# A change to a kernel

A Trainium2 kernel in Tile for eight cores. Each change is traced through the code before it is run; then its result is given, and at the end why.

## The inputs

From the reference program:

~~~python
D_MODEL = 1024
BATCH = 1
SEQ = 512
DEPTH = 1
EPS = 1e-6
ROPE_THETA = 10000.0
NEG_INF = -1e30
SWA_HEADS = 8
SWA_KV_HEADS = 2
SWA_GROUP = SWA_HEADS // SWA_KV_HEADS
SWA_HEAD_DIM = 64
SWA_WINDOW = 128
SWA_BLOCK = 128
MLA_HEADS = 8
MLA_Q_RANK = 256
MLA_KV_RANK = 128
MLA_NOPE_DIM = 64
MLA_ROPE_DIM = 32
MLA_V_DIM = 64
MLA_QK_DIM = MLA_NOPE_DIM + MLA_ROPE_DIM
MLA_Q_BLOCK = 128
SWA_WIDTH = SWA_HEADS * SWA_HEAD_DIM
MLA_WIDTH = MLA_HEADS * MLA_V_DIM
MIX_WIDTH = SWA_WIDTH + MLA_WIDTH
IN_SIZES = (SWA_HEADS * SWA_HEAD_DIM,
            SWA_KV_HEADS * SWA_HEAD_DIM,
            SWA_KV_HEADS * SWA_HEAD_DIM,
            MLA_Q_RANK,
            MLA_KV_RANK,
            MLA_ROPE_DIM)
IN_WIDTH = int(sum(IN_SIZES))
IN_SPLITS = tuple(int(v) for v in np.cumsum(IN_SIZES)[:-1])
PEER_HEADS = 8
PEER_N_KEYS = 128
PEER_EXPERTS = PEER_N_KEYS * PEER_N_KEYS
PEER_QUERY_DIM = 256
PEER_HALF_DIM = PEER_QUERY_DIM // 2
PEER_TOPK = 16
PEER_TOKEN_BLOCK = 128
def setup_float32(seed: int = 0) -> dict:
    key = jax.random.key(0)
    ks = jax.random.split(key, 20)
    f32 = jnp.float32
    nrm = lambda k, shape, s: jax.random.normal(k, shape, f32) * s
    L, D = DEPTH, D_MODEL
    return {
        "x": nrm(ks[0], (BATCH, SEQ, D), 1.0),
        "c": nrm(ks[1], (BATCH, D), 1.0),
        "w_ada": nrm(ks[2], (L, D, N_MOD * D), D ** -0.5),
        "b_ada": nrm(ks[3], (L, N_MOD * D), 0.01),
        "w_in": nrm(ks[4], (L, D, IN_WIDTH), D ** -0.5),
        "swa_sink": nrm(ks[5], (L, SWA_HEADS), 0.5),
        "mla_q_norm": 1.0 + nrm(ks[6], (L, MLA_Q_RANK), 0.02),
        "w_mla_q_up": nrm(ks[7], (L, MLA_Q_RANK, MLA_HEADS * MLA_QK_DIM), MLA_Q_RANK ** -0.5),
        "mla_kv_norm": 1.0 + nrm(ks[8], (L, MLA_KV_RANK), 0.02),
        "w_mla_kv_up": nrm(ks[9], (L, MLA_KV_RANK, MLA_HEADS * (MLA_NOPE_DIM + MLA_V_DIM)), MLA_KV_RANK ** -0.5),
        "out_norm_swa": 1.0 + nrm(ks[10], (L, SWA_WIDTH), 0.02),
        "out_norm_mla": 1.0 + nrm(ks[11], (L, MLA_WIDTH), 0.02),
        "w_out": nrm(ks[12], (L, MIX_WIDTH, D), MIX_WIDTH ** -0.5),
        "w_peer_query": nrm(ks[13], (L, D, PEER_HEADS * PEER_QUERY_DIM), D ** -0.5),
        "peer_sub_keys": nrm(ks[14], (L, PEER_HEADS, 2, PEER_N_KEYS, PEER_HALF_DIM), PEER_HALF_DIM ** -0.5),
        "peer_expert_u": nrm(ks[15], (L, PEER_EXPERTS, D), D ** -0.5),
        "peer_expert_v": nrm(ks[16], (L, PEER_EXPERTS, D), PEER_HEADS ** -0.5),
        "final_norm": 1.0 + nrm(ks[17], (D,), 0.02),
    }
def setup_float32(seed=0):
    import zlib
    import numpy as np
    out = dict(_drawn_inputs(seed))
    spreads = {}
    factors = {'b_ada': 2.931,
     'swa_sink': 8.0,
     'mla_q_norm': 8.0,
     'mla_kv_norm': 4.85,
     'out_norm_swa': 68.386,
     'out_norm_mla': 72.682,
     'final_norm': 24.993,
     'w_peer_query': 4.53,
     'peer_sub_keys': 4.682,
     'peer_expert_u': 5.101,
     'peer_expert_v': 4.53}
    for name, (base, spread) in spreads.items():
        noise = np.random.default_rng([zlib.crc32(name.encode()), seed]).standard_normal(out[name].shape)
        drawn = base * np.exp(spread * noise) if base else spread * noise
        out[name] = __import__('jax').numpy.asarray(drawn.astype(out[name].dtype))
    for name, factor in factors.items():
        out[name] = (out[name] * factor).astype(out[name].dtype)
    return out
def setup_inputs():
    return {k: jnp.asarray(v).astype(jnp.bfloat16) for k, v in setup_float32(0).items()}
~~~

## The kernel

This version passes the check below. Parts that the changes do not touch are left out, as marked.

~~~python
import ml_dtypes
import numpy as np
import concourse.bass as bass
import concourse.tile as tile
from concourse import mybir
F32, F16, BF16, U32 = mybir.dt.float32, mybir.dt.float16, mybir.dt.bfloat16, mybir.dt.uint32
ACT = mybir.ActivationFunctionType
OP = mybir.AluOpType
AX = mybir.AxisListType
GROUPS = [list(range(8))]
EPS = 1e-6
def input_shard_spec():
    cores = ("core_a", "core_b", "hbm")
    return {
        "w_ada": (None, None, cores),
        "b_ada": (None, cores),
        "swa_sink": (None, cores),
        "w_mla_q_up": (None, None, cores),
        "w_mla_kv_up": (None, None, cores),
        "w_peer_query": (None, None, cores),
        "peer_sub_keys": (None, cores, None, None, None),
        "peer_expert_u": (None, cores, None),
        "peer_expert_v": (None, cores, None),
    }
def rope(seq, dim):
    inv = 1.0 / (10000.0 ** (np.arange(0, dim, 2, dtype=np.float32) / dim))
    ang = np.arange(seq, dtype=np.float32)[None, :] * inv[:, None]
    return np.cos(ang).astype(np.float32), np.sin(ang).astype(np.float32)
def constants():
    p = np.arange(128)
    c, s = rope(512, 64)
    swa_cos, swa_sin = np.tile(c, (4, 1)), np.tile(s, (4, 1))
    c, s = rope(512, 32)
    mla = np.concatenate([np.ones((64, 512), np.float32), c, c, s, s], 0)
    lo = np.where(p[None, :] >= p[:, None], 0.0, -1e30)
    hi = np.where(p[None, :] <= p[:, None], 0.0, -1e30)
    half = (p[:, None] // 64 == p[None, :] // 64).astype(np.float32)
    d = p % 64
    rot = np.where(p[None, :] == p[:, None] + np.where(d < 32, 32, -32)[:, None], np.where(d < 32, 1.0, -1.0)[:, None], 0)
    sel = (p[:, None] % 16 == np.arange(16)[None, :]).astype(np.float32)
    return dict(
        rope=np.concatenate([swa_cos, swa_sin, mla], 1).astype(np.float16),
        f32=np.eye(128, dtype=np.float32),
        b16=np.concatenate([np.eye(128), lo, hi, half], 1).astype(ml_dtypes.bfloat16),
        f16=np.concatenate([np.eye(128), sel, np.tile(np.arange(16), (128, 1)), rot], 1).astype(np.float16),
    )
def kernel(tc, ins, outs):
# ... lines 48 to 50 left out
    K = {k: nc.inline_tensor(v, name="table_" + k) for k, v in constants().items()}
    def exchange(dst, src, kind, pattern, stream=None):
        with tc.collective(replica_groups=GROUPS, shared_outs=[dst], sems=1, stream=stream) as cc:
            (recv,) = cc.sems
            inc = cc.remote_dma_broadcast_einops(dst, src, remote_sem=recv, **{kind: pattern})
            cc.wait_inc(recv, inc, acquire=[dst])
    def rstd(out_ap, sum_ap, n):
        p = out_ap.shape[0]
        nc.scalar.activation(out_ap, sum_ap, ACT.Ln, bias=epsc[0:p, :], scale=1.0 / n)
        nc.scalar.activation(out_ap, out_ap, ACT.Exp, scale=-0.5)
    with tc.sbuf_pool(name="const", bufs=1) as cp, tc.psum_pool(name="ps", bufs=6) as pp, tc.psum_pool(
        name="pt", bufs=2
    ) as ptp, tc.sbuf_pool(name="stage", bufs=8) as sp:
        uT = cp.tile([128, 8, 2048], BF16, name="uT")
        wq = cp.tile([128, 8, 256], BF16, name="wq")
        keysT = cp.tile([128, 2, 128], BF16, name="keysT")
        ident = cp.tile([128, 128], F32, name="ident")
        cb = cp.tile([128, 512], BF16, name="cb")
        cf = cp.tile([128, 288], F16, name="cf")
        onesb = cp.tile([128, 128], BF16, name="onesb")
        iotaC = cp.tile([128, 128, 16], F16, name="iotaC")
        mod = cp.tile([128, 6, 8], F32, name="mod")
        x2T = cp.tile([128, 8, 64], F16, name="x2T")
        fn_b = cp.tile([16, 1024], BF16, name="fn_b")
        gf = cp.tile([128, 1024], F32, name="gf")
        epsc = cp.tile([128, 1], F32, name="epsc")
        nc.vector.memset(epsc[:], EPS)
        identb, maskb, halfb = cb[:, 0:128], cb[:, 128:384], cb[:, 384:512]
        ident16, sel16, iota16, rot16 = cf[:, 0:128], cf[:, 128:144], cf[:, 144:160], cf[:, 160:288]
        h2T = [cp.tile([128, 8, 32], F16, name=f"h2T{g}") for g in range(2)]
        modall = cp.tile([48, 128], F32, name="modall")
        latall = cp.tile([128, 8, 256], F16, name="latall")
        oalls = [cp.tile([128, 8, 32], F16, name=f"oall{g}") for g in range(2)]
        h2all = [cp.tile([128, 8, 256], F16, name=f"h2all{g}") for g in range(2)]
        recvs = [cp.tile([128, 3, 32], F16, name=f"recv{g}") for g in range(2)]
        grs = [cp.tile([128, 8, 16, 32], F16, name=f"gr{g}") for g in range(2)]
        prs = [cp.tile([128, 512], F16, name=f"pr{n}") for n in range(3)]
        yalls = [cp.tile([128, 1024], BF16, name=f"yall{n}") for n in range(2)]
        def after(tile_elem, event_elem):
            nc.vector.tensor_copy(tile_elem, event_elem)
        with tc.sbuf_pool(name="early", bufs=1) as ep:
            x = ep.tile([128, 4, 1024], BF16, name="x")
            wt = [ep.tile([128, 4, 896], BF16, name=f"wt{q}") for q in range(2)]
            xn = ep.tile([128, 4, 1024], F16, name="xn")
            ropet = ep.tile([128, 3, 512], F16, name="ropet")
            rows = ep.tile([19, 128], BF16, name="rows")
            bada = ep.tile([6, 128], BF16, name="bada")
            xo = ep.tile([64, 1024], BF16, name="xo")
            wqup = ep.tile([128, 2, 128], BF16, name="wqup")
            wkv = ep.tile([128, 128], BF16, name="wkv")
            sink = ep.tile([128, 1], BF16, name="sink")
            w_out = ep.tile([128, 8, 1024], BF16, name="w_out")
            wa = [sp.tile([128, 2, 768], BF16, name="stage") for _ in range(4)]
# ... lines 104 to 119 left out
            def load_w_in(q):
                nc.sync.dma_start(
                    out=wt[q][:, :, 192:864],
                    in_=w_in[512 * q : 512 * q + 512, 512:1184].rearrange("(k p) n -> p k n", p=128),
                )
                nc.sync.dma_start(
                    out=wt[q][:, :, 0:64],
                    in_=w_in[512 * q : 512 * q + 512, bass.ds(pid * 64, 64)].rearrange("(k p) n -> p k n", p=128),
                )
# ... lines 129 to 131 left out
            rowf = ep.tile([19, 128], F32, name="rowf")
            nc.vector.tensor_copy(rowf[:], rows[:])
            cols_p = pp.tile([128, 512], F32, name="ps")
            nc.tensor.transpose(cols_p[:, 0:19], rowf[:], ident[0:19, 0:19])
            cols = ep.tile([128, 19], F32, name="cols")
            nc.vector.tensor_copy(cols[:], cols_p[:, 0:19])
            cact = ep.tile([128, 8], F16, name="cact")
            sg = ep.tile([128, 8], F32, name="sg")
# ... lines 140 to 144 left out
            mod_p = pp.tile([128, 512], F32, name="ps")
# ... lines 146 to 155 left out
            modc = ep.tile([128, 6], F32, name="modc")
            nc.vector.tensor_copy(modc[:], mod_p[:, 0:6])
            modr_p = pp.tile([128, 512], F32, name="ps")
            nc.tensor.transpose(modr_p[0:6, 0:128], modc[:], ident[:])
            modr = ep.tile([6, 128], F32, name="modr")
# ... lines 161 to 168 left out
            for t in range(4):
                nc.sync.dma_start(
                    out=xo[16 * t : 16 * t + 16, :], in_=ins["x"][0, bass.ds(pid * 16 + 128 * t, 16), :]
                )
            exchange(modall[:], modr[:], "repeat", "R p f -> S (R p) f")
            modt_p = pp.tile([128, 512], F32, name="ps")
            nc.tensor.transpose(modt_p[:, 0:48], modall[:], ident[0:48, 0:48])
            nc.vector.tensor_copy(mod[:].rearrange("p a b -> p (a b)"), modt_p[:, 0:48])
            sc1 = ep.tile([128, 8], F32, name="sc1")
            nc.vector.tensor_scalar(sc1[:], mod[:, 1, :], 1.0, None, OP.add)
            sc2 = ep.tile([128, 8], F32, name="sc2")
            nc.vector.tensor_scalar(sc2[:], mod[:, 4, :], 1.0, None, OP.add)
            ss = ep.tile([128, 4], F32, name="ss")
            rs = ep.tile([128, 4], F32, name="rs")
# ... lines 183 to 191 left out
            hT = ep.tile([128, 8, 512], F16, name="x")
            xt_p = [pp.tile([128, 2, 512], F16, name="ps") for _ in range(4)]
# ... lines 194 to 223 left out
            hTo = ep.tile([128, 8, 4, 16], F16, name="hTo")
# ... lines 225 to 227 left out
            lat_p = pp.tile([128, 4, 64], F32, name="ps")
# ... lines 229 to 237 left out
            latsq = ep.tile([128, 3, 64], BF16, name="latsq")
            latg = ep.tile([128, 3, 64], F16, name="latg")
            latr = ep.tile([128, 2, 64], F32, name="latr")
            lats = ep.tile([128, 4, 64], F16, name="lats")
# ... lines 242 to 247 left out
            qks = ep.tile([128, 6, 512], F16, name="xn")
            kT, qT, kvn, rot = (qks[:, a, :] for a in range(4))
            qTa, kTa = qks[0:64, 4, :], qks[0:64, 5, :]
            pq = pp.tile([128, 512], F32, name="ps")
            def proj_qk(ks):
                for k in ks:
                    nc.tensor.matmul(
                        pq[:], lhsT=wt[k // 4][:, k % 4, 0:128], rhs=hT[:, k, :], start=(k == 0), stop=(k == 7)
                    )
            proj_qk(range(3))
            pl = pp.tile([128, 2, 64], F32, name="ps")
# ... lines 259 to 272 left out
            def load_u(q, event):
                raw = sp.tile([128, 2, 1024], BF16, name="stage")
                if event is not None:
                    after(raw[0:1, 0, 0:1], event)
                nc.sync.dma_start(
                    out=raw[:],
                    in_=ins["peer_expert_u"][0, 256 * q : 256 * q + 256, :].rearrange("(e p) d -> p e d", p=128),
                )
                raws.append(raw)
            def load_keys(event):
                after(wq[0:1, 0, 0:1], event)
                nc.sync.dma_start(out=wq[:], in_=ins["w_peer_query"][0].rearrange("(k p) n -> p k n", p=128))
                nc.sync.dma_start(out=keys[:], in_=ins["peer_sub_keys"][0, 0].rearrange("a n d -> n a d"))
            keys = ep.tile([128, 2, 128], BF16, name="keys")
# ... lines 287 to 298 left out
            def transpose_u(n):
                et, h = n // 2, n % 2
                p = ptp.tile([128, 4, 128], BF16, name="pt")
                for k in range(4):
                    nc.tensor.transpose(
                        p[:, k, :], raws[et // 2][:, et % 2, 512 * h + 128 * k : 512 * h + 128 * k + 128], identb
                    )
                dst = uT[:, 4 * h : 4 * h + 4, 128 * et : 128 * et + 128]
                if h:
                    nc.scalar.copy(dst, p[:])
                else:
                    nc.vector.tensor_copy(dst, p[:])
            fill = iter(range(32))
            def fillers(n):
                for _ in range(n):
                    transpose_u(next(fill))
            qk = ep.tile([128, 512], F16, name="tmp", bufs=3)
            nc.scalar.copy(qk[:], pq[:])
            ra = ep.tile([128, 512], F16, name="tmp", bufs=3)
            nc.vector.tensor_tensor(ra[:], qk[:], ropet[:, 0, :], OP.mult)
            p = pp.tile([128, 512], F32, name="ps")
            nc.tensor.matmul(p[:], lhsT=rot16, rhs=qk[:], start=True, stop=True)
            rb = ep.tile([128, 512], F16, name="tmp", bufs=3)
# ... lines 322 to 324 left out
            vA = ep.tile([128, 4, 64], F16, name="vA")
            p = pp.tile([128, 512], F32, name="ps")
# ... lines 327 to 336 left out
            sinkf = ep.tile([128, 2], F32, name="sinkf")
# ... lines 338 to 340 left out
            vB = ep.tile([128, 4, 64], F16, name="vB")
            class Half:
                pass
            def begin(g):
                h = Half()
                h.g = g
                h.stat = ep.tile([128, 12, 2], F32, name="stat", bufs=2)
                h.PB = ep.tile([128, 2, 512], F16, name="PB", bufs=2)
                h.PBT = ep.tile([128, 4, 256], F16, name="PBT", bufs=2)
                h.PA = ep.tile([128, 2, 384], F16, name="PA", bufs=2)
                h.PAT = ep.tile([128, 2, 384], F16, name="PAT", bufs=2)
                h.oT = ep.tile([128, 8, 2, 16], F16, name="oT", bufs=2)
                h.spans = []
                for i in range(2):
                    n = 2 * g + i
                    lo, hi = max(0, n - 1), min(4, n + 2)
                    h.spans.append((lo, (hi - lo) * 128))
                return h
            def scores_a(h):
                h.sA = []
                for i in range(2):
                    n = 2 * h.g + i
                    lo, w = h.spans[i]
                    p = pp.tile([128, 512], F32, name="ps")
                    nc.tensor.matmul(
                        p[:, 0:w],
                        lhsT=qTa[:, 128 * n : 128 * n + 128],
                        rhs=kTa[:, 128 * lo : 128 * lo + w],
                        start=True,
                        stop=False,
                        skip_group_check=True,
                    )
                    masks = ([(0, 0)] if n > 0 else []) + ([(w - 128, 128)] if n < 3 else [])
                    for m, (col, mk) in enumerate(masks):
                        nc.tensor.matmul(
                            p[:, col : col + 128],
                            lhsT=identb,
                            rhs=maskb[:, mk : mk + 128],
                            start=False,
                            stop=(m == len(masks) - 1),
                            skip_group_check=True,
                        )
                    h.sA.append(p)
            def softmax_a(h):
                for i in range(2):
                    m, nm, z, rz, es = (h.stat[:, a, i : i + 1] for a in range(4, 9))
                    p, w = h.sA[i], h.spans[i][1]
                    nc.vector.reduce_max(m, p[:, 0:w], AX.X)
                    nc.vector.tensor_scalar(nm, m, sinkf[:, 1:2], -0.125, OP.max, OP.mult)
                    nc.scalar.activation(h.PA[:, i, 0:w], p[:, 0:w], ACT.Exp, bias=nm, scale=0.125, accum_out=z)
                    nc.scalar.activation(es, sinkf[:, 0:1], ACT.Exp, bias=nm)
            def scale_a(h):
                nc.vector.tensor_tensor(h.stat[:, 6, :], h.stat[:, 6, :], h.stat[:, 8, :], OP.add)
                nc.vector.reciprocal(h.stat[:, 7, :], h.stat[:, 6, :])
                for i in range(2):
                    w = h.spans[i][1]
                    nc.vector.tensor_scalar(
                        h.PA[:, i, 0:w], h.PA[:, i, 0:w], h.stat[:, 7, i : i + 1], None, OP.mult
                    )
            def turn_a(h):
                p = pp.tile([128, 2, 384], F16, name="ps")
                for i in range(2):
                    w = h.spans[i][1]
                    for j in range(w // 128):
                        nc.tensor.transpose(
                            p[:, i, 128 * j : 128 * j + 128], h.PA[:, i, 128 * j : 128 * j + 128], ident16
                        )
                for i in range(2):
                    w = h.spans[i][1]
                    nc.vector.tensor_copy(h.PAT[:, i, 0:w], p[:, i, 0:w])
            tok = lambda a: a.rearrange("p (t s f) -> p s t f", t=2, s=8)
            def out_a(h):
                oa = pp.tile([128, 512], F32, name="ps")
                for i in range(2):
                    lo, w = h.spans[i]
                    for j in range(w // 128):
                        nc.tensor.matmul(
                            oa[0:64, 128 * i : 128 * i + 128],
                            lhsT=vA[:, lo + j, :],
                            rhs=h.PAT[:, i, 128 * j : 128 * j + 128],
                            start=(j == 0),
                            stop=(j == w // 128 - 1),
                        )
                nc.scalar.copy(h.oT[0:64], tok(oa[0:64, 0:256]))
            def scores_b(h):
                h.sB = []
                for i in range(2):
                    t = 2 * h.g + i
                    p = pp.tile([128, 512], F32, name="ps")
                    nc.tensor.matmul(
                        p[:], lhsT=qT[0:96, 128 * t : 128 * t + 128], rhs=kT[0:96, :], start=True, stop=True
                    )
                    h.sB.append(p)
            def softmax_b(h):
                for i in range(2):
                    m, nm, z = (h.stat[:, a, i : i + 1] for a in range(3))
                    p = h.sB[i]
                    nc.vector.reduce_max(m, p[:], AX.X)
                    nc.vector.tensor_scalar(nm, m, -scB, None, OP.mult)
                    nc.scalar.activation(h.PB[:, i, :], p[:], ACT.Exp, bias=nm, scale=scB, accum_out=z)
            def scale_b(h):
                for i in range(2):
                    nc.vector.reciprocal(h.stat[:, 3, i : i + 1], h.stat[:, 2, i : i + 1])
                    nc.vector.tensor_scalar(h.PB[:, i, :], h.PB[:, i, :], h.stat[:, 3, i : i + 1], None, OP.mult)
            def turn_b(h):
                p = pp.tile([128, 4, 256], F16, name="ps")
                for i in range(2):
                    for j in range(4):
                        nc.tensor.transpose(
                            p[:, j, 128 * i : 128 * i + 128], h.PB[:, i, 128 * j : 128 * j + 128], ident16
                        )
                nc.scalar.copy(h.PBT[:, 0:2, :], p[:, 0:2, :])
                nc.vector.tensor_copy(h.PBT[:, 2:4, :], p[:, 2:4, :])
            def out_b(h):
                ob = pp.tile([128, 512], F32, name="ps")
                for j in range(4):
                    nc.tensor.matmul(
                        ob[64:128, 0:256], lhsT=vB[:, j, :], rhs=h.PBT[:, j, :], start=(j == 0), stop=(j == 3)
                    )
                nc.vector.tensor_copy(h.oT[64:128], tok(ob[64:128, 0:256]))
                exchange(
                    oalls[h.g][:], h.oT[:].rearrange("p s t f -> p s (t f)"), "rearrange", "R P S F -> S P R F",
                    stream="heads",
                )
            bc = lambda a: a.unsqueeze(2).to_broadcast([128, 8, 32])
            bm = lambda a: a.unsqueeze(1).to_broadcast([128, 8, 32])
            def mix(h):
                oall = oalls[h.g]
                og = ep.tile([128, 8, 32], F16, name="og", bufs=2)
                osq = ep.tile([128, 8, 32], BF16, name="osq", bufs=2)
                nc.scalar.activation(osq[:], oall[:], ACT.Square)
                nc.vector.tensor_tensor(og[:], oall[:], bc(gmix), OP.mult)
                p = pp.tile([128, 512], F32, name="ps")
                for r in range(8):
                    nc.tensor.matmul(p[:, 0:32], lhsT=halfb, rhs=osq[:, r, :], start=(r == 0), stop=(r == 7))
                mr = ep.tile([128, 32], F32, name="mr", bufs=2)
                rstd(mr[:], p[:, 0:32], 512)
                h.og, h.mr = og, mr
            def mix_end(h):
                h.mixT = ep.tile([128, 8, 32], F16, name="mixT", bufs=2)
                nc.vector.tensor_tensor(h.mixT[:], h.og[:], bm(h.mr[:]), OP.mult)
            def residual(h):
                xg = x2T[:, :, 32 * h.g : 32 * h.g + 32]
                xf = ep.tile([128, 8, 32], F32, name="xf", bufs=2)
                xp = pp.tile([128, 8, 32], F32, name="ps")
                for n in range(8):
                    for r in range(8):
                        nc.tensor.matmul(
                            xp[:, n, :],
                            lhsT=w_out[:, r, 128 * n : 128 * n + 128],
                            rhs=h.mixT[:, r, :],
                            start=(r == 0),
                            stop=(r == 7),
                        )
                nc.vector.tensor_tensor(xf[:], xp[:], bc(mod[:, 2, :]), OP.mult)
                nc.vector.tensor_tensor(xg, xf[:], xoT[:, :, 32 * h.g : 32 * h.g + 32], OP.add)
            def second_norm(h):
                xg = x2T[:, :, 32 * h.g : 32 * h.g + 32]
                xsq = ep.tile([128, 8, 32], BF16, name="xsq", bufs=2)
                nc.scalar.activation(xsq[:], xg, ACT.Square)
                x2s = ep.tile([128, 8, 32], F32, name="x2s", bufs=2)
                nc.vector.tensor_tensor(x2s[:], xg, bc(sc2[:]), OP.mult)
                p = pp.tile([128, 512], F32, name="ps")
                for n in range(8):
                    nc.tensor.matmul(p[:, 0:32], lhsT=onesb[:], rhs=xsq[:, n, :], start=(n == 0), stop=(n == 7))
                r2 = ep.tile([128, 32], F32, name="r2", bufs=2)
                rstd(r2[:], p[:, 0:32], 1024)
                nc.vector.tensor_tensor(x2s[:], x2s[:], bm(r2[:]), OP.mult)
                nc.vector.tensor_tensor(h2T[h.g][:], x2s[:], bc(mod[:, 3, :]), OP.add)
                exchange(
                    h2all[h.g][:],
                    h2T[h.g][:].rearrange("p a b -> p (a b)"),
                    "repeat",
                    "R p f -> S p R f",
                    stream="h2",
                )
            h0, h1 = begin(0), begin(1)
            scores_a(h0)
            t4 = lambda a: a.rearrange("p (t r f) -> p t r f", t=4, r=8)
            nc.scalar.copy(t4(kvn), lat[:, 0])
            p = pp.tile([128, 512], F32, name="ps")
            for a in range(2):
                nc.tensor.matmul(t4(p[:]), lhsT=wqup[:, a, :], rhs=lat[:, 1 + a], start=(a == 0), stop=(a == 1))
            nc.vector.tensor_tensor(t4(rot[64:128, :]), lat[64:128, 3], t4(ropet[64:128, 2, :]), OP.mult)
            nc.vector.tensor_tensor(kT[64:96, :], rot[64:96, :], rot[96:128, :], OP.add)
            nc.vector.tensor_tensor(qT, p[:], ropet[:, 2, :], OP.mult)
            nc.vector.tensor_tensor(qT[64:96, :], qT[64:96, :], qT[96:128, :], OP.add)
            p = pp.tile([128, 512], F32, name="ps")
# ... lines 529 to 532 left out
            p = pp.tile([128, 512], F32, name="ps")
# ... lines 534 to 552 left out
            xoT = ep.tile([128, 8, 64], BF16, name="xoT")
            xo_p = ptp.tile([128, 8, 64], BF16, name="pt")
# ... lines 555 to 557 left out
            mix(h0)
            softmax_b(h1)
            mix_end(h0)
            scale_a(h1)
            scale_b(h1)
            residual(h0)
            turn_a(h1)
            second_norm(h0)
            sent = h2T[0][0:1, 0, 0:1]
            load_u(5, sent)
            load_u(6, None)
            load_u(7, None)
            turn_b(h1)
            out_a(h1)
            out_b(h1)
            p = ptp.tile([128, 4, 128], BF16, name="pt")
            for a in range(2):
                nc.tensor.transpose(p[:, a, :], keys[:, a, :], identb)
            nc.scalar.copy(keysT[:], p[:, 0:2, :])
            fillers(8)
            mix(h1)
            mix_end(h1)
            residual(h1)
            second_norm(h1)
            order.__exit__(None, None, None)
            gf16 = ep.tile([128, 8], F16, name="gf16")
            nc.vector.tensor_copy(gf16[:], mod[:, 5, :])
            for b in range(2):
                p = ptp.tile([128, 512], F32, name="pt")
                for a in range(4):
                    nc.tensor.matmul(
                        p[:, 128 * a : 128 * a + 128],
                        lhsT=gf16[:, 4 * b + a : 4 * b + a + 1].to_broadcast([128, 128]),
                        rhs=ident16,
                        start=True,
                        stop=True,
                    )
                nc.scalar.copy(gf[:, 512 * b : 512 * b + 512], p[:])
            nc.gpsimd.tensor_copy(
                iotaC[:, 0:16, :], iota16.unsqueeze(2).to_broadcast([128, 16, 16])
            )
            for b in range(1, 8):
                nc.gpsimd.tensor_scalar(iotaC[:, 16 * b : 16 * b + 16, :], iotaC[:, 0:16, :], 16.0 * b, None, OP.add)
            nc.sync.dma_start(out=fn_b[:], in_=ins["final_norm"][:].unsqueeze(0).to_broadcast([16, 1024]))
        with tc.sbuf_pool(name="late", bufs=1, reuse_waits="tile") as lp:
            def top16(vals, idx, src, tmp):
                nc.vector.max(vals[:, 0:8], src)
                nc.vector.match_replace(tmp, vals[:, 0:8], src, -3e38)
                nc.vector.max(vals[:, 8:16], tmp)
                nc.vector.max_index(idx[:, 0:8], vals[:, 0:8], src)
                nc.vector.max_index(idx[:, 8:16], vals[:, 8:16], tmp)
            def retrieve(g, h2v):
                qh = lp.tile([128, 2, 256], F16, name="qh", bufs=2)
                for a in range(2):
                    p = pp.tile([128, 512], F32, name="ps")
                    for k in range(8):
                        nc.tensor.matmul(
                            p[:, 0:256],
                            lhsT=wq[:, k, 128 * a : 128 * a + 128],
                            rhs=h2v[:, :, k, :],
                            start=(k == 0),
                            stop=(k == 7),
                        )
                    nc.scalar.copy(
                        qh[:, a, :].rearrange("p (t s f) -> p t s f", t=2, s=8),
                        p[:, 0:256].rearrange("p (s t f) -> p t s f", t=2, s=8),
                    )
                p = pp.tile([128, 4, 128], F32, name="ps")
                for a in range(2):
                    for t in range(2):
                        nc.tensor.matmul(
                            p[:, 2 * a + t, :],
                            lhsT=qh[:, a, 128 * t : 128 * t + 128],
                            rhs=keysT[:, a, :],
                            start=True,
                            stop=True,
                        )
                s = lp.tile([128, 4, 128], F32, name="s", bufs=2)
                nc.scalar.copy(s[:], p[:])
                vals = lp.tile([128, 4, 16], F32, name="vals", bufs=2)
                idx = lp.tile([128, 4, 16], U32, name="idx", bufs=2)
                s2 = lp.tile([128, 128], F32, name="s2", bufs=2)
                for l in range(4):
                    top16(vals[:, l, :], idx[:, l, :], s[:, l, :], s2[:])
                idxf = lp.tile([128, 4, 16], F16, name="idxf", bufs=2)
                nc.vector.tensor_copy(idxf[:], idx[:])
                cand = lp.tile([128, 2, 16, 16], F32, name="cand")
# ... lines 645 to 650 left out
                best = lp.tile([128, 2, 16], F32, name="best", bufs=2)
                pos = lp.tile([128, 2, 16], U32, name="pos", bufs=2)
                c2 = lp.tile([128, 256], F32, name="c2", bufs=2)
                for t in range(2):
                    top16(best[:, t, :], pos[:, t, :], cand[:, t].rearrange("p a b -> p (a b)"), c2[:])
                pq = lp.tile([128, 4, 16], U32, name="pq", bufs=2)
                nc.vector.tensor_scalar(pq[:, 0:2, :], pos[:], 4, None, OP.logical_shift_right)
                nc.vector.tensor_scalar(pq[:, 2:4, :], pos[:], 15, None, OP.bitwise_and)
                pqf = lp.tile([128, 4, 16], F16, name="pqf", bufs=2)
                nc.vector.tensor_copy(pqf[:], pq[:])
                eq = lp.tile([128, 4, 16, 16], F16, name="eq")
# ... lines 662 to 666 left out
                ijg = lp.tile([128, 3, 2, 16], F16, name="ijg", bufs=2)
                with nc.allow_low_precision(reason="sums of one non-zero integer below 128"):
                    nc.vector.tensor_reduce(
                        ijg[:, 0:2].rearrange("p a t k -> p (a t) k"), eq[:], AX.X, OP.add
                    )
                e = lp.tile([128, 2, 16], F32, name="e", bufs=2)
                nc.vector.tensor_tensor(e[:], best[:], best[:, :, 0:1].to_broadcast([128, 2, 16]), OP.subtract)
                nc.scalar.activation(e[:], e[:], ACT.Exp)
                z = lp.tile([128, 2, 1], F32, name="z", bufs=2)
                nc.vector.tensor_reduce(z[:, :, 0], e[:], AX.X, OP.add)
                nc.vector.reciprocal(z[:], z[:])
                nc.vector.tensor_tensor(ijg[:, 2], e[:], z[:].to_broadcast([128, 2, 16]), OP.mult)
                p = ptp.tile([128, 3, 2, 128], F16, name="pt")
                for a in range(3):
                    for t in range(2):
                        nc.tensor.transpose(p[0:16, a, t, :], ijg[:, a, t, :], ident16)
                send = lp.tile([16, 8, 3, 2, 16], F16, name="send", bufs=2)
                for a in range(3):
                    nc.scalar.copy(
                        send[:, :, a].rearrange("k s t f -> k t s f"),
                        p[0:16, a].rearrange("k t (s f) -> k t s f", s=8),
                    )
                recv = recvs[g]
                exchange(
                    recv[:].rearrange("p a c -> p (a c)"),
# ... lines 692 to 696 left out
                return recv
            def gates(g, recv):
                gs = lp.tile([128, 128, 32], F16, name="gs")
                for t in range(2):
                    A = lp.tile([128, 128, 16], F16, name="A", bufs=2)
                    B = lp.tile([128, 128, 16], F16, name="B", bufs=2)
                    col = lambda a: recv[:, a, 16 * t : 16 * t + 16].unsqueeze(1).to_broadcast([128, 128, 16])
                    nc.vector.tensor_tensor(A[:], iotaC[:], col(0), OP.is_equal)
                    nc.vector.tensor_tensor(A[:], A[:], col(2), OP.mult)
                    nc.vector.tensor_tensor(B[:], iotaC[:], col(1), OP.is_equal)
                    for c4 in range(4):
                        p = ptp.tile([128, 4, 128], F32, name="pt")
                        for a in range(4):
                            c = 4 * c4 + a
                            nc.tensor.matmul(p[:, a, :], lhsT=B[:, :, c], rhs=A[:, :, c], start=True, stop=True)
                        c0 = 16 * t + 4 * c4
                        nc.scalar.copy(gs[:, :, c0 : c0 + 4].rearrange("p i c -> p c i"), p[:])
                gr = grs[g]
                exchange(
                    gr[:].rearrange("p r i c -> p r (i c)"),
                    gs[:].rearrange("p (s i) c -> p s (i c)", s=8),
                    "rearrange",
                    "R P S F -> S P R F",
                    stream="gates",
                )
            def activate(g, h2v):
                for i in range(16):
                    if g == 0 and i >= 4:
                        fillers(2)
                    p = pp.tile([128, 512], F32, name="ps")
                    for k in range(8):
                        nc.tensor.matmul(
                            p[:, 0:256],
                            lhsT=uT[:, k, 128 * i : 128 * i + 128],
                            rhs=h2v[:, :, k, :],
                            start=(k == 0),
                            stop=(k == 7),
                        )
                    nc.scalar.activation(actg[g][:, i].rearrange("p a b -> p (a b)"), p[:, 0:256], ACT.Gelu)
            actg, v = [], []
            for g in range(2):
                h2v = h2all[g][:].rearrange("p r (k c) -> p r k c", k=8)
                gates(g, retrieve(g, h2v))
                actg.append(lp.tile([128, 16, 8, 32], F16, name=f"actg{g}"))
                activate(g, h2v)
                if g == 0:
                    for q in range(8):
                        v.append(sp.tile([128, 2, 1024], BF16, name="stage"))
                        nc.sync.dma_start(
                            out=v[q][:],
                            in_=ins["peer_expert_v"][0, 256 * q : 256 * q + 256, :].rearrange("(e p) d -> p e d", p=128),
                        )
            tc.keep_in_program_order(nc.scalar.preload_act_table_set("natural_log_exp_and_others"))
            for ct in range(4):
                g, h = ct // 2, ct % 2
                W = lp.tile([128, 16, 8, 16], F16, name="W", bufs=2)
# ... lines 753 to 760 left out
                fs = lp.tile([16, 4], F32, name="fs", bufs=2)
                y = lp.tile([16, 1024], F32, name="y", bufs=2)
                yj = lp.tile([16, 512], BF16, name="yj", bufs=2)
                for b in range(2):
                    sl = slice(512 * b, 512 * b + 512)
                    pa = pp.tile([128, 512], F32, name="ps")
# ... lines 767 to 774 left out
                    po = lp.tile([128, 512], F16, name="po", bufs=3)
# ... lines 776 to 778 left out
                    ys = ptp.tile([128, 512], F32, name="pt")
# ... lines 780 to 793 left out
                yo = lp.tile([16, 1024], BF16, name="yo", bufs=2)
# ... lines 795 to 800 left out
~~~

## The check

Each version is built for the chip and then run in the instruction-level simulator with its race detector on. The run must end, and the outputs must be finite and agree with the reference within bounds. A version can fail by a data race, a semaphore race, a deadlock, NaN or inf, wrong values, a read of memory that it has not written, or a refusal by the build. The simulator fills memory that was never written with NaN and refuses most reads of bytes that still belong to an earlier tile. Tile gives a tile its slot at its first write; tiles of one tag take their slots in the order in which the code first writes them, while other ready work may be reordered; a deadlock over slots is found when the kernel is built.

## Change 1, to the kernel above

~~~diff
--- before.py
+++ after.py
@@ -42,6 +42,7 @@
         rope=np.concatenate([swa_cos, swa_sin, mla], 1).astype(np.float16),
         f32=np.eye(128, dtype=np.float32),
         b16=np.concatenate([np.eye(128), lo, hi, half], 1).astype(ml_dtypes.bfloat16),
+        iota=np.tile(np.repeat(np.arange(128), 16), (128, 1)).astype(np.float16),
         f16=np.concatenate([np.eye(128), sel, np.tile(np.arange(16), (128, 1)), rot], 1).astype(np.float16),
     )
 def kernel(tc, ins, outs):
@@ -68,11 +69,9 @@
         cb = cp.tile([128, 512], BF16, name="cb")
         cf = cp.tile([128, 288], F16, name="cf")
         onesb = cp.tile([128, 128], BF16, name="onesb")
-        iotaC = cp.tile([128, 128, 16], F16, name="iotaC")
         mod = cp.tile([128, 6, 8], F32, name="mod")
         x2T = cp.tile([128, 8, 64], F16, name="x2T")
-        fn_b = cp.tile([16, 1024], BF16, name="fn_b")
-        gf = cp.tile([128, 1024], F32, name="gf")
+        gf16 = cp.tile([128, 8], F16, name="gf16")
         epsc = cp.tile([128, 1], F32, name="epsc")
         nc.vector.memset(epsc[:], EPS)
         identb, maskb, halfb = cb[:, 0:128], cb[:, 128:384], cb[:, 384:512]
@@ -85,6 +84,8 @@
         recvs = [cp.tile([128, 3, 32], F16, name=f"recv{g}") for g in range(2)]
         grs = [cp.tile([128, 8, 16, 32], F16, name=f"gr{g}") for g in range(2)]
         prs = [cp.tile([128, 512], F16, name=f"pr{n}") for n in range(3)]
+        actg = [cp.tile([128, 16, 8, 32], F16, name="actg0")]
+        scores = [cp.tile([128, 4, 128], F32, name="scores")]
         yalls = [cp.tile([128, 1024], BF16, name=f"yall{n}") for n in range(2)]
         def after(tile_elem, event_elem):
             nc.vector.tensor_copy(tile_elem, event_elem)
@@ -178,6 +179,7 @@
             nc.vector.tensor_scalar(sc1[:], mod[:, 1, :], 1.0, None, OP.add)
             sc2 = ep.tile([128, 8], F32, name="sc2")
             nc.vector.tensor_scalar(sc2[:], mod[:, 4, :], 1.0, None, OP.add)
+            nc.gpsimd.tensor_copy(gf16[:], mod[:, 5, :])
             ss = ep.tile([128, 4], F32, name="ss")
             rs = ep.tile([128, 4], F32, name="rs")
             for t in range(4):
@@ -304,7 +306,7 @@
                         p[:, k, :], raws[et // 2][:, et % 2, 512 * h + 128 * k : 512 * h + 128 * k + 128], identb
                     )
                 dst = uT[:, 4 * h : 4 * h + 4, 128 * et : 128 * et + 128]
-                if h:
+                if n % 2 or n >= 12:
                     nc.scalar.copy(dst, p[:])
                 else:
                     nc.vector.tensor_copy(dst, p[:])
@@ -514,6 +516,48 @@
                     "R p f -> S p R f",
                     stream="h2",
                 )
+            h2v = [h2all[g][:].rearrange("p r (k c) -> p r k c", k=8) for g in range(2)]
+            def queries(g, pool):
+                qh = pool.tile([128, 2, 256], F16, name="qh")
+                for a in range(2):
+                    p = pp.tile([128, 512], F32, name="ps")
+                    for k in range(8):
+                        nc.tensor.matmul(
+                            p[:, 0:256],
+                            lhsT=wq[:, k, 128 * a : 128 * a + 128],
+                            rhs=h2v[g][:, :, k, :],
+                            start=(k == 0),
+                            stop=(k == 7),
+                        )
+                    nc.scalar.copy(
+                        qh[:, a, :].rearrange("p (t s f) -> p t s f", t=2, s=8),
+                        p[:, 0:256].rearrange("p (s t f) -> p t s f", t=2, s=8),
+                    )
+                p = pp.tile([128, 4, 128], F32, name="ps")
+                for a in range(2):
+                    for t in range(2):
+                        nc.tensor.matmul(
+                            p[:, 2 * a + t, :],
+                            lhsT=qh[:, a, 128 * t : 128 * t + 128],
+                            rhs=keysT[:, a, :],
+                            start=True,
+                            stop=True,
+                        )
+                nc.scalar.copy(scores[g][:], p[:])
+            def activate(g, tiles):
+                for i in tiles:
+                    if g == 0 and i >= 4:
+                        fillers(2)
+                    p = pp.tile([128, 512], F32, name="ps")
+                    for k in range(8):
+                        nc.tensor.matmul(
+                            p[:, 0:256],
+                            lhsT=uT[:, k, 128 * i : 128 * i + 128],
+                            rhs=h2v[g][:, :, k, :],
+                            start=(k == 0),
+                            stop=(k == 7),
+                        )
+                    nc.scalar.activation(actg[g][:, i].rearrange("p a b -> p (a b)"), p[:, 0:256], ACT.Gelu)
             h0, h1 = begin(0), begin(1)
             scores_a(h0)
             t4 = lambda a: a.rearrange("p (t r f) -> p t r f", t=4, r=8)
@@ -563,77 +607,39 @@
             residual(h0)
             turn_a(h1)
             second_norm(h0)
-            sent = h2T[0][0:1, 0, 0:1]
+            turn_b(h1)
+            out_a(h1)
+            out_b(h1)
+            sent = h1.oT[64:65, 0, 0, 0:1]
             load_u(5, sent)
             load_u(6, None)
             load_u(7, None)
-            turn_b(h1)
-            out_a(h1)
-            out_b(h1)
             p = ptp.tile([128, 4, 128], BF16, name="pt")
             for a in range(2):
                 nc.tensor.transpose(p[:, a, :], keys[:, a, :], identb)
             nc.scalar.copy(keysT[:], p[:, 0:2, :])
-            fillers(8)
+            fillers(3)
+            queries(0, ep)
+            fillers(2)
             mix(h1)
             mix_end(h1)
+            fillers(3)
             residual(h1)
             second_norm(h1)
             order.__exit__(None, None, None)
-            gf16 = ep.tile([128, 8], F16, name="gf16")
-            nc.vector.tensor_copy(gf16[:], mod[:, 5, :])
-            for b in range(2):
-                p = ptp.tile([128, 512], F32, name="pt")
-                for a in range(4):
-                    nc.tensor.matmul(
-                        p[:, 128 * a : 128 * a + 128],
-                        lhsT=gf16[:, 4 * b + a : 4 * b + a + 1].to_broadcast([128, 128]),
-                        rhs=ident16,
-                        start=True,
-                        stop=True,
-                    )
-                nc.scalar.copy(gf[:, 512 * b : 512 * b + 512], p[:])
-            nc.gpsimd.tensor_copy(
-                iotaC[:, 0:16, :], iota16.unsqueeze(2).to_broadcast([128, 16, 16])
-            )
-            for b in range(1, 8):
-                nc.gpsimd.tensor_scalar(iotaC[:, 16 * b : 16 * b + 16, :], iotaC[:, 0:16, :], 16.0 * b, None, OP.add)
+        with tc.sbuf_pool(name="late", bufs=1, reuse_waits="tile") as lp:
+            iotaC = lp.tile([128, 128, 16], F16, name="iotaC")
+            nc.sync.dma_start(out=iotaC[:], in_=K["iota"][:, :].rearrange("p (a b) -> p a b", b=16))
+            fn_b = lp.tile([16, 1024], BF16, name="fn_b")
             nc.sync.dma_start(out=fn_b[:], in_=ins["final_norm"][:].unsqueeze(0).to_broadcast([16, 1024]))
-        with tc.sbuf_pool(name="late", bufs=1, reuse_waits="tile") as lp:
             def top16(vals, idx, src, tmp):
                 nc.vector.max(vals[:, 0:8], src)
                 nc.vector.match_replace(tmp, vals[:, 0:8], src, -3e38)
                 nc.vector.max(vals[:, 8:16], tmp)
                 nc.vector.max_index(idx[:, 0:8], vals[:, 0:8], src)
                 nc.vector.max_index(idx[:, 8:16], vals[:, 8:16], tmp)
-            def retrieve(g, h2v):
-                qh = lp.tile([128, 2, 256], F16, name="qh", bufs=2)
-                for a in range(2):
-                    p = pp.tile([128, 512], F32, name="ps")
-                    for k in range(8):
-                        nc.tensor.matmul(
-                            p[:, 0:256],
-                            lhsT=wq[:, k, 128 * a : 128 * a + 128],
-                            rhs=h2v[:, :, k, :],
-                            start=(k == 0),
-                            stop=(k == 7),
-                        )
-                    nc.scalar.copy(
-                        qh[:, a, :].rearrange("p (t s f) -> p t s f", t=2, s=8),
-                        p[:, 0:256].rearrange("p (s t f) -> p t s f", t=2, s=8),
-                    )
-                p = pp.tile([128, 4, 128], F32, name="ps")
-                for a in range(2):
-                    for t in range(2):
-                        nc.tensor.matmul(
-                            p[:, 2 * a + t, :],
-                            lhsT=qh[:, a, 128 * t : 128 * t + 128],
-                            rhs=keysT[:, a, :],
-                            start=True,
-                            stop=True,
-                        )
-                s = lp.tile([128, 4, 128], F32, name="s", bufs=2)
-                nc.scalar.copy(s[:], p[:])
+            def find(g):
+                s = scores[g]
                 vals = lp.tile([128, 4, 16], F32, name="vals", bufs=2)
                 idx = lp.tile([128, 4, 16], U32, name="idx", bufs=2)
                 s2 = lp.tile([128, 128], F32, name="s2", bufs=2)
@@ -676,6 +682,8 @@
                 nc.vector.tensor_reduce(z[:, :, 0], e[:], AX.X, OP.add)
                 nc.vector.reciprocal(z[:], z[:])
                 nc.vector.tensor_tensor(ijg[:, 2], e[:], z[:].to_broadcast([128, 2, 16]), OP.mult)
+                return ijg
+            def send_slots(g, ijg):
                 p = ptp.tile([128, 3, 2, 128], F16, name="pt")
                 for a in range(3):
                     for t in range(2):
@@ -686,16 +694,15 @@
                         send[:, :, a].rearrange("k s t f -> k t s f"),
                         p[0:16, a].rearrange("k t (s f) -> k t s f", s=8),
                     )
-                recv = recvs[g]
                 exchange(
-                    recv[:].rearrange("p a c -> p (a c)"),
+                    recvs[g][:].rearrange("p a c -> p (a c)"),
                     send[:].rearrange("k s a t f -> k s (a t f)"),
                     "rearrange",
                     "R k S f -> S (R k) f",
                     stream="slots",
                 )
-                return recv
-            def gates(g, recv):
+            def gates(g):
+                recv = recvs[g]
                 gs = lp.tile([128, 128, 32], F16, name="gs")
                 for t in range(2):
                     A = lp.tile([128, 128, 16], F16, name="A", bufs=2)
@@ -719,33 +726,36 @@
                     "R P S F -> S P R F",
                     stream="gates",
                 )
-            def activate(g, h2v):
-                for i in range(16):
-                    if g == 0 and i >= 4:
-                        fillers(2)
-                    p = pp.tile([128, 512], F32, name="ps")
-                    for k in range(8):
-                        nc.tensor.matmul(
-                            p[:, 0:256],
-                            lhsT=uT[:, k, 128 * i : 128 * i + 128],
-                            rhs=h2v[:, :, k, :],
-                            start=(k == 0),
-                            stop=(k == 7),
-                        )
-                    nc.scalar.activation(actg[g][:, i].rearrange("p a b -> p (a b)"), p[:, 0:256], ACT.Gelu)
-            actg, v = [], []
-            for g in range(2):
-                h2v = h2all[g][:].rearrange("p r (k c) -> p r k c", k=8)
-                gates(g, retrieve(g, h2v))
-                actg.append(lp.tile([128, 16, 8, 32], F16, name=f"actg{g}"))
-                activate(g, h2v)
-                if g == 0:
-                    for q in range(8):
-                        v.append(sp.tile([128, 2, 1024], BF16, name="stage"))
-                        nc.sync.dma_start(
-                            out=v[q][:],
-                            in_=ins["peer_expert_v"][0, 256 * q : 256 * q + 256, :].rearrange("(e p) d -> p e d", p=128),
-                        )
+            found = [find(0)]
+            activate(0, range(16))
+            v = []
+            for q in range(8):
+                v.append(sp.tile([128, 2, 1024], BF16, name="stage"))
+                nc.sync.dma_start(
+                    out=v[q][:],
+                    in_=ins["peer_expert_v"][0, 256 * q : 256 * q + 256, :].rearrange("(e p) d -> p e d", p=128),
+                )
+            scores.append(lp.tile([128, 4, 128], F32, name="scores"))
+            queries(1, lp)
+            send_slots(0, found[0])
+            gates(0)
+            found.append(find(1))
+            actg.append(lp.tile([128, 16, 8, 32], F16, name="actg1"))
+            activate(1, range(16))
+            send_slots(1, found[1])
+            gates(1)
+            gf = lp.tile([128, 1024], F32, name="gf")
+            for b in range(2):
+                p = ptp.tile([128, 512], F32, name="pt")
+                for a in range(4):
+                    nc.tensor.matmul(
+                        p[:, 128 * a : 128 * a + 128],
+                        lhsT=gf16[:, 4 * b + a : 4 * b + a + 1].to_broadcast([128, 128]),
+                        rhs=ident16,
+                        start=True,
+                        stop=True,
+                    )
+                nc.scalar.copy(gf[:, 512 * b : 512 * b + 512], p[:])
             tc.keep_in_program_order(nc.scalar.preload_act_table_set("natural_log_exp_and_others"))
             for ct in range(4):
                 g, h = ct // 2, ct % 2
~~~

### Trace

1. Hunks in order.
 - `constants`: adds `iota`, [128, 2048] fp16, to DRAM tables.
 - const pool: drops `iotaC`, `fn_b`, `gf`; adds `gf16`, `actg0`, `scores`.
 - after `sc2`: GpSimd copy `mod[:, 5, :]` to `gf16`.
 - `transpose_u`: from n = 12 all copies go to ScalarE.
 - before `begin`: `h2v`, `queries`, `activate` (tags `ps`, `qh`).
 - `load_u(5)` moves behind `out_b(h1)`, event now `h1.oT[64:65, 0, 0, 0:1]`; fillers split 3, 2, 3; `queries(0, ep)` inserted; iota building and `gf` building removed there.
 - late pool: iota and `fn_b` by DMA; `retrieve` split into `find` and `send_slots`; `gates(g)` reads `recvs[g]`.
 - main loop unrolled by hand; `gf` built after `gates(1)`, tag `pt`.

2. Does the new table give the old values? Before, `iotaC[:, 0:16, :]` held `iota16` broadcast, so element (a, b) held a, and block b added 16b. `np.repeat(np.arange(128), 16)` puts a at flat 16a to 16a+15, and `"p (a b) -> p a b", b=16` reads a back. First 0, middle 64, last 127, all exact in fp16. The source has 2048 columns and the destination 128 x 16. Values agree, and source and destination dtypes are both fp16, so the sync DMA does not cast.

3. Who writes the renamed buffers before the first read? `gf16` is written by GpSimd from `mod`, an SBUF tile, so the PSUM ban on GpSimd is not touched. The VectorE write of `mod` stands a few lines earlier, and Tile orders the two. `gf` is a late tile written for b = 0 (columns 0:512) and b = 1 (512:1024) before the `ct` loop. `fn_b` is filled whole, [16, 1024], by the DMA. `scores[0]` is written by `nc.scalar.copy(scores[g][:], p[:])` in `queries(0, ep)`; `find(0)` reads it later. `scores.append` precedes `queries(1, lp)`, and `actg.append` precedes `activate(1, ...)`. Each index exists when it is used.

4. Is the event operand legal? `h1.oT` is [128, 8, 2, 16], so `[64:65, 0, 0, 0:1]` is [1, 1], and `raw[0:1, 0, 0:1]` is [1, 1]. The VectorE copy reads partition 64 and writes partition 0. It has one tensor input, so the two-input quadrant hang has no A here; a change of start quadrant between operands is also made by the kept line adding `rot[96:128, :]` into `kT[64:96, :]`. Partition 64 of `oT` is written by `nc.vector.tensor_copy(h.oT[64:128], ...)` inside `out_b(h1)`, now ahead of the read. The copied value is overwritten by the DMA into `raw`, which Tile orders after it.

5. Do the transposes reach each `uT` tile before its matmul? Fillers 3 + 2 + 3 = 8 cover n = 0..7, et 0..3, raws 0 and 1. `activate(0)` for i = 0..3 needs just these. At i = 4 two more give n = 8, 9, et 4. At i = 9 the total is 8 + 12 = 20, covering et 9. At i = 15 it is 8 + 24 = 32, covering et 15, and the iterator of 32 ends exactly. `activate(1)` calls none. The changed test `n % 2 or n >= 12` leaves `dst`, which depends on h alone, alone. Every column is written once.

6. Can `queries(0, ep)` stand in the ordered region without a cycle between cores? It reads `h2all[0]`, filled by the exchange in `second_norm(h0)`, which every core issues before it. That send depends on `mix(h0)` and the first heads exchange, both earlier. Nothing required by a peer for that exchange lies behind `queries(0)`. `wq` and `keys` come from `load_keys`, whose call is left out, but its transposes into `keysT` stand just above. The exchange sequence remains h2 for 0, heads for 1, h2 for 1, slots 0, gates 0, slots 1, gates 1. The wait crosses cores but closes no circle.

7. Do the `stage` slots still turn over? Eight slots: four `wa`, then raws 0..3, then raws 4..7 on the `wa` slots; then v[0..7]. v[0] needs raw 0 released, whose last reader is transpose n = 3; v[7] needs raw 7, last read at n = 31 in `activate(0)`. These transposes precede the v loads in program order and need no v. The delayed raws 5 to 7 hold n = 20..31, used only from i = 10. In code order the iota and `fn_b` loads precede v and, for their bytes, wait only for early tiles. No cycle appears.

8. Late-pool and PSUM slots. `ijg` has two buffers, and `found[0]` and `found[1]` may both live: `found[0]` is last read by `send_slots(0)`, before `find(1)`. `qh` now has one buffer in each pool, each used once. `gs` has one; `gates(1)` waits for the first exchange to have read it, which depends on nothing later. Up to `gf`, the late `pt` order is 24 fillers, slots 0, gates 0, slots 1, gates 1, `gf`; each of these tiles is evacuated by a copy directly after it. `queries` holds at most a few of six `ps` slots, each drained by ScalarE.

9. Does space hold? Constants lose 4096 + 2048 + 4096 = 10240 bytes and gain 32 + 8192 + 2048 = 10272: growth 32. Printed const tiles come to about 90048 bytes afterwards, and the stage pool is 32768. The early pool gains `qh` 1024 and loses `gf16` 32; its printed tiles sum to about 88640. Sum 211456 against about 208 KiB. Tiles on left-out lines cannot be added, so this total is a remaining doubt rather than a finding. The late pool falls: gains 4096 + 2048 + 4096 + 2048, loses `actg0` 8192, `s` 4096 and one `qh` 1024.

10. Do late tiles overwrite early data? Removing the GpSimd iota work also removes no wait for others: `iotaC` now lies over early bytes, and its DMA is a tracked first write in a pool with `reuse_waits="tile"`. `qh` in `ep` is last read before the pool closes. `gates` reads `recvs[g]`, acquired by the exchange in `send_slots(g)` before it, and `col(a)` slices are unchanged. The remote-write targets `recvs`, `grs` and `h2all` remain in the never-reused const pool, so no peer can land bytes on a recycled slot.

11. Do the accumulation groups stay sound? `queries` runs two k-loops with separate tiles and `start=(k == 0)`. Its four score matmuls each use start and stop on disjoint columns of one bank, as do the `gf` matmuls; a start clears bits, not data, by the Trainium skill's PSUM page, and none of these adds again later. Values remain whole.

12. Weighing: no fault was found in order, values or slots. The riskiest new access is the early read of `h2all[0]` in `queries(0, ep)`, closed by `cc.wait_inc(recv, inc, acquire=[dst])` in the exchange issued earlier. The main remaining doubt is the extra early kilobyte, which the printed tiles leave room for. The forecast is a pass.

Verdict before the run: it passes the check (chance of passing: 77 in 100).

### Result

The version passed the check.

## Why change 1 passed

A near version deadlocked:

~~~text
concourse.bass_interp.DeadlockException: Deadlock detected!
Core 0, ins I-968, BassTilePoolBoundary (release boundary of pool early) from kernel.py::91 deadlocked waiting for instruction I-979, InstMax from kernel.py::638 to complete in instruction I-968
Core 0, ins I-968, BassTilePoolBoundary (release boundary of pool early) from kernel.py::91 deadlocked waiting for instruction I-985, InstMatchReplace from kernel.py::639 to complete in instruction I-968
Core 0, ins I-968, BassTilePoolBoundary (release boundary of pool early) from kernel.py::91 deadlocked waiting for instruction I-987, InstMaxIndex from kernel.py::641 to complete in instruction I-968
[cut]
~~~

From that version to this one:

~~~diff
--- before.py
+++ after.py
@@ -86,4 +86,5 @@
         prs = [cp.tile([128, 512], F16, name=f"pr{n}") for n in range(3)]
         actg = [cp.tile([128, 16, 8, 32], F16, name="actg0")]
+        scores = [cp.tile([128, 4, 128], F32, name="scores")]
         yalls = [cp.tile([128, 1024], BF16, name=f"yall{n}") for n in range(2)]
         def after(tile_elem, event_elem):
@@ -517,5 +518,4 @@
                 )
             h2v = [h2all[g][:].rearrange("p r (k c) -> p r k c", k=8) for g in range(2)]
-            scores = []
             def queries(g, pool):
                 qh = pool.tile([128, 2, 256], F16, name="qh")
@@ -544,7 +544,5 @@
                             stop=True,
                         )
-                s = pool.tile([128, 4, 128], F32, name="s")
-                nc.scalar.copy(s[:], p[:])
-                scores.append(s)
+                nc.scalar.copy(scores[g][:], p[:])
             def activate(g, tiles):
                 for i in tiles:
@@ -738,4 +736,5 @@
                     in_=ins["peer_expert_v"][0, 256 * q : 256 * q + 256, :].rearrange("(e p) d -> p e d", p=128),
                 )
+            scores.append(lp.tile([128, 4, 128], F32, name="scores"))
             queries(1, lp)
             send_slots(0, found[0])
~~~

The place most easily broken is the score tile for half 0. `queries(0, ep)` fills it while pool `early` is open, and `find(0)` reads it only after `late` has opened. In this version the target of `nc.scalar.copy(scores[g][:], p[:])` is a const-pool tile for g = 0, from `scores = [cp.tile([128, 4, 128], F32, name="scores")]`, so no reader of an early tile stands behind the close of `early`.

In the near version the tile was `s = pool.tile([128, 4, 128], F32, name="s")` with pool = `ep`. Its message says the `release boundary of pool early` waits for `InstMax`, `InstMatchReplace` and `InstMaxIndex`. These match the three calls in `top16` that take `src`: the first `max`, `match_replace` and the first `max_index`. They write `vals`, `tmp` and `idx`, all tiles of `late`, which likely cannot start before that boundary; the uncut lines do not print this half.

The rule, from the message: a pool's release waits for every reader of its tiles, so none may depend on what follows the release. In the passing kernel before the change, `s` was an `lp` tile and the query work ran inside `late`, which protected it. For half 1, `scores` is again an `lp` tile. `qh` may stay in `ep`, since its last reader is inside `queries`.

On a chip. No chip run of this version is shown, and a pass in the simulator leaves that open.

The trace in hindsight. The forecast was right. One remark is false: step 5 says that `dst` depends on `h` alone, but its columns, `128 * et : 128 * et + 128`, follow `et` as well. This does no harm, since the changed test only picks the engine that copies. Step 10 came nearest to the deciding point: it asked whether late tiles overwrite early data, and cleared `qh` as last read before the pool closes. It did not ask this of the scores. Step 3 notes that "`find(0)` reads it later" without saying that the const pool makes that safe, and step 12 names the read of `h2all[0]` as riskiest instead. Step 9's sums recount exactly: 90048 + 32768 + 88640 = 211456 against about 208 KiB. The pass settles its doubt about space, and bears out steps 6 and 7, which found no cycle. Step 7's order of `stage` slots and step 6's call of `load_keys` rest on left-out lines.

To carry over. When a producer moves into an earlier pool and its consumer stays in a later one, check each tile passed between them: it must belong to a pool that outlives the boundary, or the earlier pool's release waits for a reader that stands behind it.
